# A change to a kernel

A Trainium2 kernel in Tile for eight cores. Each change is traced through the code before it is run; then its result is given, and at the end why.

## The inputs

From the reference program:

~~~python
D_MODEL = 1024
BATCH = 1
SEQ = 2048
DEPTH = 1
N_MIXERS = 3
NORM_EPS = 1e-6
NEG_INF = -1e30
RWKV_HEAD_DIM = 64
RWKV_HEADS = D_MODEL // RWKV_HEAD_DIM
DECAY_LORA = 64
ICLR_LORA = 64
VALUE_LORA = 32
GATE_LORA = 128
RWKV_GN_EPS = 64e-5
N_RWKV_LAYERS = len(range(0, DEPTH, N_MIXERS))
N_VRES = N_RWKV_LAYERS - 1
NSA_HEADS = 16
NSA_KV_GROUPS = 2
NSA_HEAD_DIM = D_MODEL // NSA_HEADS
CMP_BLOCK = 32
CMP_STRIDE = 16
CMP_HIDDEN = 256
SLC_BLOCK = 64
SLC_TOPK = 16
WINDOW = 512
Q_BLOCK = 128
FORCE_BONUS = 1e4
NSA_IN_DIM = NSA_HEADS * NSA_HEAD_DIM + 6 * NSA_KV_GROUPS * NSA_HEAD_DIM + 3 * NSA_HEADS
N_NSA_LAYERS = len(range(1, DEPTH, N_MIXERS))
GLA_HEADS = 4
GLA_KEY_DIM = D_MODEL // 2
GLA_VAL_DIM = D_MODEL
GLA_GATE_LORA = 16
GLA_TAU = 16.0
GLA_CHUNK = 64
GLA_NORM_EPS = 1e-5
GLA_IN_DIM = 2 * GLA_KEY_DIM + 2 * GLA_VAL_DIM + GLA_GATE_LORA
N_GLA_LAYERS = len(range(2, DEPTH, N_MIXERS))
D_FF = 2816
FFN_CONV = 3
~~~

The reference program's inputs, by name, type and shape, before any split over the cores:

~~~text
x: bfloat16 [1, 2048, 1024]
norm_g: bfloat16 [1, 4, 1024]
ffn_w_in: bfloat16 [1, 1024, 5632]
ffn_conv_w: bfloat16 [1, 3, 2816]
ffn_conv_b: bfloat16 [1, 2816]
ffn_w_out: bfloat16 [1, 2816, 1024]
rwkv_mu: bfloat16 [1, 6, 1024]
rwkv_w_rkv: bfloat16 [1, 3, 1024, 1024]
rwkv_w0: bfloat16 [1, 1024]
rwkv_w1: bfloat16 [1, 1024, 64]
rwkv_w2: bfloat16 [1, 64, 1024]
rwkv_a0: bfloat16 [1, 1024]
rwkv_a1: bfloat16 [1, 1024, 64]
rwkv_a2: bfloat16 [1, 64, 1024]
rwkv_g1: bfloat16 [1, 1024, 128]
rwkv_g2: bfloat16 [1, 128, 1024]
rwkv_k_k: bfloat16 [1, 1024]
rwkv_k_a: bfloat16 [1, 1024]
rwkv_r_k: bfloat16 [1, 16, 64]
rwkv_ln_w: bfloat16 [1, 1024]
rwkv_ln_b: bfloat16 [1, 1024]
rwkv_w_o: bfloat16 [1, 1024, 1024]
rwkv_v0: bfloat16 [0, 1024]
rwkv_v1: bfloat16 [0, 1024, 32]
rwkv_v2: bfloat16 [0, 32, 1024]
nsa_w_in: bfloat16 [0, 1024, 1840]
nsa_cmp_w1: bfloat16 [0, 2, 2048, 256]
nsa_cmp_b1: bfloat16 [0, 2, 256]
nsa_cmp_w2: bfloat16 [0, 2, 256, 64]
nsa_cmp_pe: bfloat16 [0, 2, 32, 64]
nsa_w_o: bfloat16 [0, 1024, 1024]
gla_w_in: bfloat16 [0, 1024, 3088]
gla_a_up: bfloat16 [0, 16, 512]
gla_a_bias: bfloat16 [0, 512]
gla_norm_w: bfloat16 [0, 256]
gla_w_o: bfloat16 [0, 1024, 1024]
~~~

## The kernel

This version passes the check below. Parts that the changes do not touch are left out, as marked.

~~~python
import math
import numpy as np
import ml_dtypes
import concourse.bass as bass
from concourse import mybir
from concourse.kernels.custom_comms.mesh import tile_mesh_allgather_device, tile_mesh_alltoall_device
BF = mybir.dt.bfloat16
F32 = mybir.dt.float32
AF = mybir.ActivationFunctionType
OP = mybir.AluOpType
AX = mybir.AxisListType
GROUPS = [list(range(8))]
D = 1024
NF = 22
EPS = 1e-6
# ... lines 16 to 18 left out
def _consts():
# ... lines 20 to 22 left out
    def add(name, m):
        nonlocal pos
        m = np.asarray(m, np.float32)
        assert m.shape[0] == 128
        cols[name] = (pos, pos + m.shape[1])
        pos += m.shape[1]
        mats.append(m)
# ... lines 30 to 41 left out
    add("tri", tri.reshape(128, 130))
    t = np.arange(64)
    add("maskL", np.concatenate([s[:, None] < t[None], s[:, None] <= t[None]], 1))
    i64 = (s[:, None] == t[None]).astype(np.float32)
    add("xinit", np.concatenate([i64, np.zeros((128, 448))], 1))
    add("nqinit", np.concatenate([i64, np.zeros((128, 64)), i64, np.zeros((128, 64))], 1))
    ii, jj = s[:, None], t[None]
    for b in (1, 2, 4, 8, 16, 32):
        m = (ii // (2 * b) == jj // (2 * b)) & ((ii // b) % 2 == 1) & ((jj // b) % 2 == 0)
# ... lines 51 to 64 stand in the diff
    add("hones", ho)
# ... lines 66 to 72 stand in the diff
    tab = np.zeros((8, 128, 9), np.float32)
    for r in range(8):
        if r:
            tab[r, :, r - 1] = 1
# ... lines 77 to 86 stand in the diff
        i64 = C["xinit"][:, 0:64]
        xt = keep.tile([128, 2, D], BF, name="xt")
        xh = keep.tile([1, D], BF, name="xh", tag="kxh")
        rtab = keep.tile([128, 9], F32, name="rtab")
        prow = keep.tile([96, 128], BF, name="prow")
        crow = keep.tile([88, 128], BF, name="crow")
        par = keep.tile([128, 96], F32, name="par")
        cpar = keep.tile([128, 88], F32, name="cpar")
        kas = keep.tile([128, 2, 8], F32, name="kas")
        ha0 = keep.tile([128, 8], F32, name="ha0")
        wl = keep.tile([128, 8, 256], BF, name="wl", tag="kwl")
        w2 = keep.tile([65, D], BF, name="w2", tag="kw2")
        a2 = keep.tile([128, D], BF, name="a2", tag="ka2")
        g2 = keep.tile([128, D], BF, name="g2")
        rhrk = keep.tile([128, 8, 2], BF, name="rhrk")
        small = keep.tile([128, 64], F32, name="small")
        epsn = keep.tile([128, 4], F32, name="epsn")
        x = ins["x"]
        S = nc.sync
        S.dma_start(out=xt[:], in_=x[0, bass.ds(pid * 256, 256), :].rearrange("(t p) d -> p t d", p=128))
        S.dma_start(out=cst[:], in_=cdram[:, :])
        S.dma_start(out=prow[0:48], in_=ins["rwkv_mu"][0].rearrange("c (k p) -> (c k) p", p=128))
        S.dma_start(out=prow[80:88], in_=ins["norm_g"][0, 0].rearrange("(k p) -> k p", p=128))
        S.dma_start(out=xh[:], in_=x[0, bass.ds((pid * 256 + 2047) % 2048, 1), :])
        S.dma_start(out=rtab[:], in_=tdram[bass.ds(pid, 1), :, :].rearrange("o p f -> (o p) f"))
        for n, nm in ((48, "rwkv_k_k"), (56, "rwkv_k_a"), (64, "rwkv_a0")):
            S.dma_start(out=prow[n:n + 8], in_=ins[nm][0].rearrange("(k p) -> k p", p=128))
        S.dma_start(out=prow[72:80], in_=ins["rwkv_r_k"][0].rearrange("(k h) n -> k (h n)", h=2))
        S.dma_start(out=prow[88:96], in_=ins["norm_g"][0, 2].rearrange("(k p) -> k p", p=128))
        S.dma_start(out=wl[:, :, 0:64], in_=ins["rwkv_w1"][0].rearrange("(k p) n -> p k n", p=128))
        S.dma_start(out=wl[:, :, 64:128], in_=ins["rwkv_a1"][0].rearrange("(k p) n -> p k n", p=128))
        S.dma_start(out=wl[:, :, 128:256], in_=ins["rwkv_g1"][0].rearrange("(k p) n -> p k n", p=128))
        S.dma_start(out=w2[0:64], in_=ins["rwkv_w2"][0])
        S.dma_start(out=w2[64:65], in_=ins["rwkv_w0"][0:1, :])
        S.dma_start(out=a2[64:128], in_=ins["rwkv_a2"][0])
        V.memset(epsn[:, 0:1], 64e-5)
        V.memset(epsn[:, 1:2], EPS)
        V.memset(epsn[:, 2:3], 15 * math.log(2.0))
        V.memset(epsn[:, 3:4], -0.5)
        w2pool_ctx = tc.sbuf_pool(name="wrkv", bufs=1, side="right")
        wpool = w2pool_ctx.__enter__()
        wrr = wpool.tile([128, 8, D], BF, name="wrr")
        wrk_ = wpool.tile([128, 8, D], BF, name="wrk_")
        wv = keep.tile([128, 8, D], BF, name="wv", tag="wvo")
        wr = [wrr, wrk_, wv]
        wsrc = ins["rwkv_w_rkv"][0].rearrange("c (k p) n -> c p k n", p=128)
        for c in (1, 2, 0):
            for q in range(2):
                S.dma_start(out=wr[c][:, 4 * q:4 * q + 4, :], in_=wsrc[c][:, 4 * q:4 * q + 4, :])
        S.dma_start(out=g2[:], in_=ins["rwkv_g2"][0])
        S.dma_start(out=crow[0:66], in_=ins["ffn_conv_w"][0].rearrange("s (f p) -> (s f) p", p=128))
        S.dma_start(out=crow[66:88], in_=ins["ffn_conv_b"][0].rearrange("(f p) -> f p", p=128))
        wos = ins["rwkv_w_o"][0].rearrange("(k p) n -> p k n", p=128)
        wis = ins["ffn_w_in"][0].rearrange("(k p) (j n) -> p k j n", p=128, j=2)
        p1ctx = tc.sbuf_pool(name="ph1", bufs=1)
        p1 = p1ctx.__enter__()
# ... lines 143 to 160 stand in the diff
        act(small[0:1, 60:61], small[0:1, 61:62], AF.Exp)
        MU, KK, KA, A0, RK, G0, G2 = 0, 48, 56, 64, 72, 80, 88
        def mu(c, k=None):
# ... lines 164 to 170 stand in the diff
            P.tensor_tensor(small[rows, 8 + t:9 + t], small[rows, 4 + t:5 + t], epsn[rows, 3:4], OP.pow)
        rh = p1.tile([1, 1], BF, name="rh")
        dg = p1.tile([128, 2, 128], BF, name="dg")
        pt = bank("sc", BF)
        T.transpose(pt[:, 0:96], prow[:], C["ident"][0:96, 0:96])
        V.tensor_copy(par[:], pt[:, 0:96])
        for t in range(2):
            V.tensor_scalar(dg[:, t], C["ident"], small[:, 8 + t:9 + t], None, OP.mult)
        V.tensor_tensor(rh[:], small[0:1, 10:11], rtab[0:1, 8:9], OP.mult)
        hp = bank("sc")
# ... lines 181 to 197 left out
        for c, a, b in ((1, 0, 64), (4, 64, 128), (5, 128, 256)):
            P.tensor_tensor(wlm[:, :, a:b], wl[:, :, a:b], mu(c).unsqueeze(2).broadcast_to([128, 8, b - a]), OP.mult)
        V.tensor_tensor(wld, wl[:], wlm, OP.subtract)
        for q in range(4):
            qs = slice(2 * q, 2 * q + 2)
            V.tensor_tensor(xx[:, qs], yT[:, qs, 1:257], yT[:, qs, 2:258], OP.subtract)
        for k in range(8):
            V.scalar_tensor_tensor(xmk[:, k], xx[:, k], mu(2, k), yT[:, k, 2:258], OP.mult, OP.add)
        V.tensor_scalar(kas[:, 0], par[:, KA:KA + 8], 0.5, None, OP.mult)
        V.tensor_scalar(kas[:, 1], par[:, KA:KA + 8], -0.5, 1.0, OP.mult, OP.add)
        V.tensor_scalar(ha0[:], par[:, A0:A0 + 8], 0.5, None, OP.mult)
        V.tensor_tensor(rhrk[:], par[:, RK:RK + 8].unsqueeze(2).broadcast_to([128, 8, 2]),
                        C["hones"].unsqueeze(1).broadcast_to([128, 8, 2]), OP.mult)
        for k in range(8):
            P.tensor_scalar(xmr[:, k], xx[:, k], mu(0, k), None, OP.mult)
        for q in range(2):
            qs = slice(4 * q, 4 * q + 4)
            V.tensor_tensor(xmr[:, qs], xmr[:, qs], yT[:, qs, 2:258], OP.add)
        for k in range(8):
            P.tensor_scalar(tmpv[:, k], xx[:, k], mu(3, k), None, OP.mult)
        def sw(ap, k8=True):
            return ap.rearrange("p k (t s n) -> p k t s n", t=2, s=2)
        for q in range(2):
            qs = slice(4 * q, 4 * q + 4)
            for e in range(2):
# ... lines 223 to 329 stand in the diff
            cum = bank("sc")
            cumv = cum[:, 0:260].rearrange("p (c n) -> p c n", c=4)
            for t in range(2):
                mm(cum[:, t * 130:t * 130 + 130], sigw[:, t, p * 128:p * 128 + 128], C["tri"])
            PR = pw.tile([128, 4, 65], BF, name="PR")
            PB = pw.tile([128, 4, 65], BF, name="PB")
            act(PR[:], cumv, AF.Exp, scale=EM)
            act(PB[:], cumv, AF.Exp, scale=-EM)
            act(PC[:, p], cumv[:, :, 0], AF.Exp, scale=-EM)
# ... lines 339 to 353 stand in the diff
            V.tensor_tensor(ar[:, 1], rs[:], PR[:, :, 1:65], OP.mult)
# ... lines 355 to 368 stand in the diff
                Lv = L[:].rearrange("p (c n) -> p c n", c=4)
# ... lines 370 to 391 stand in the diff
                uo = (c % 2) * 64
                vo = 64 - uo
                mm(rpv[uo:uo + 64, c // 2, 0], ar[:, 0, c, :], C["ident"])
            for c in range(4):
                uo = (c % 2) * 64
# ... lines 397 to 403 stand in the diff
            for i in range(2):
                for h in range(2):
# ... lines 406 to 412 stand in the diff
            def bc(nm):
                return C[nm].unsqueeze(1).broadcast_to([128, 8, 64])
            Tn = pw.tile([128, 8, 64], BF, name="Tn", bufs=4)
            Tt = pw.tile([128, 8, 64], BF, name="Tt", bufs=4)
            b, bv = ibank()
            for p, h, c, us, u in units(g):
                mm(bv[us, u], lts[us, p, h, c, 0:64], i64[us])
            V.tensor_tensor(Tn[:], bv, bc("m1"), OP.mult)
            for e in range(2):
                us = slice(e * 64, e * 64 + 64)
# ... lines 423 to 433 stand in the diff
                    mm(bv[us, u], Ym[us, u], Tt[us, u])
                act(Tt2[:], bv, AF.Copy)
                if lv != 32:
                    Tn2 = pw.tile([128, 8, 64], BF, name="Tn", bufs=4)
                    b, bv = ibank()
                    for p, h, c, us, u in units(g):
                        mm(bv[us, u], Tt[us, u], Ym[us, u])
# ... lines 441 to 446 stand in the diff
                gv = gp[:].rearrange("p (t j n) -> p t j n", t=2, j=2)
                for t in range(2):
                    for h in range(2):
                        for e in range(2):
# ... lines 451 to 461 stand in the diff
                    us = slice(e * 64, e * 64 + 64)
                    n = bank("L")
                    nv = n[:, 0:256].rearrange("p (t j n) -> p t j n", t=2, j=2)
                    nq.append(nv)
                    mm(n[:, 0:256], C["ident"], C["nqinit"], True, False)
                    for t in range(2):
                        c = 2 * t + e
                        for h in range(2):
                            hs = slice(h * 64, h * 64 + 64)
# ... lines 471 to 481 stand in the diff
                    hs = slice(h * 64, h * 64 + 64)
                    mm(Xv[hs, 0, 0:64], bkt[0:64, 0, hs], Gs[0:64, 0, hs], False, True)
                for c in range(4):
# ... lines 485 to 492 stand in the diff
                            mm(Xv[hs, c, :], NT[hs, c], Xh[hs, p, c - 1], False, True)
# ... lines 494 to 514 stand in the diff
        wip = wictx.__enter__()
        FQ = [(0, 6), (6, 12), (12, 17), (17, 22)]
        wiq = []
        def load_wi(pool, q, gate=None):
            f0, f1 = FQ[q]
            n = (f1 - f0) * 128
            w = pool.tile([128, 8, 2, n], BF, name=f"wi{q}")
            wiq.append(w)
            if gate is not None:
                V.tensor_copy(w[0:1, 0:8:2, :, 0], gate.rearrange("o (a b) -> o a b", b=2))
            for k in range(0, 8, 2):
                for j in range(2):
                    S.dma_start(out=w[:, k:k + 2, j], in_=wis[:, k:k + 2, j, f0 * 128:f1 * 128])
        payin = p1.tile([128, 8, 128], BF, name="payin")
        tile_mesh_alltoall_device(tc, payin[:], pay[:], replica_groups=GROUPS)
        So = p1.tile([128, 8, 64], BF, name="So")
        V.memset(So[:, 0], 0.0)
        V.tensor_copy(So[:, 1], payin[:, 0, 64:128])
        for r in range(1, 7):
            sp = bank("sc")
            for h in range(2):
                hs = slice(h * 64, h * 64 + 64)
                mm(sp[hs, 0:64], payin[hs, r, 0:64], So[hs, r])
# ... lines 538 to 543 stand in the diff
            for c in range(1, 4):
                for h in range(2):
                    hs = slice(h * 64, h * 64 + 64)
                    mm(qv[hs, c - 1], Xh[hs, p, c - 1, 0:64], Qt[hs, p, c])
            V.tensor_scalar(Qq[:, p, 1:4], qv, PC[:, p, 0:1], None, OP.mult)
            P.tensor_scalar(Qq[:, p, 0], Qt[:, p, 0], PC[:, p, 0:1], None, OP.mult)
        Gz = p1.tile([128, 2, D], BF, name="Gz", tag="xmr")
        Bz = p1.tile([128, 2, D], BF, name="Bz", tag="xmk")
        for t in range(2):
            V.tensor_tensor(Bz[:, t].rearrange("p (h n) -> p h n", h=16), vu[:, t].rearrange("p (h n) -> p h n", h=16),
                            bon[:, t].unsqueeze(2).broadcast_to([128, 16, 64]), OP.mult)
            V.tensor_tensor(Bz[:, t], Bz[:, t], lnb[:], OP.add)
            for hf in range(2):
                sl = slice(hf * 512, hf * 512 + 512)
# ... lines 558 to 562 left out
        yctx = tc.psum_pool(name="py", bufs=1, reuse_waits="tile")
        py = yctx.__enter__()
        psctx = tc.psum_pool(name="ps2", bufs=2, reuse_waits="tile")
        ps = psctx.__enter__()
# ... lines 567 to 569 left out
        for t in (1, 0):
            for h in range(2):
                mm(Y[t, h][:], zz[0:1, 0:128], zz[0:1, :], True, False)
                hs = slice(h * 64, h * 64 + 64)
                for p in range(8):
                    for e in range(2):
                        c = 2 * t + e
                        vo = 64 - e * 64
                        mm(Y[t, h][vo:vo + 64, p * 64:p * 64 + 64], lts[:, p, h, c, 64:128], HV[:, c, 2 * p + h, :], False, True)
                for p in range(8):
                    for e in range(2):
                        c = 2 * t + e
                        vo = 64 - e * 64
                        if c:
                            mm(Y[t, h][vo:vo + 64, p * 64:p * 64 + 64], Qt[hs, p, c], Xh[hs, p, c - 1, 64:128], False, True)
# ... lines 585 to 594 stand in the diff
        halo_in = keep.tile([128, 16], BF, name="halo_in")
        for t in (1, 0):
            for h in range(2):
                hs = slice(h * 64, h * 64 + 64)
                for p in range(8):
                    for e in range(2):
                        c = 2 * t + e
                        vo = 64 - e * 64
# ... lines 603 to 610 stand in the diff
                zv = pv(zb[:, t])
                V.tensor_tensor(zv, Y[t, h][:].rearrange("p (q n) -> p q n", q=8),
                                rstd[:, t, h].unsqueeze(2).broadcast_to([128, 8, 64]), OP.mult)
                V.tensor_tensor(zv, zv, pv(Gz[:, t]), OP.mult)
                V.tensor_tensor(zv, zv, pv(Bz[:, t]), OP.add)
            for q in range(2):
                zp = ps.tile([128, 512], F32, name="tr")
                for p4 in range(4):
                    p = 4 * q + p4
                    mm(zp[:, p4 * 128:p4 * 128 + 128], zb[:, t, p * 128:p * 128 + 128], C["perm"])
                zo = zT[:, 4 * q:4 * q + 4, t * 128:t * 128 + 128]
                if q:
                    V.tensor_copy(zo, zp[:].rearrange("p (a n) -> p a n", a=4))
                else:
                    act(zo, zp[:].rearrange("p (a n) -> p a n", a=4), AF.Copy)
            ops = []
            for hf in range(2):
                op = ps.tile([128, 512], F32, name="wo")
                ops.append(op)
                for k in range(8):
                    mm(op[:], zT[:, k, t * 128:t * 128 + 128], wo[:, k, hf * 512:hf * 512 + 512], k == 0, k == 7)
# ... lines 632 to 652 stand in the diff
                    i = tp[:, k4 * 128:k4 * 128 + 128]
                    if k4 % 2:
                        act(o, i, AF.Identity, scale=par[:, G2 + k:G2 + k + 1])
                    else:
                        V.tensor_scalar(o, i, par[:, G2 + k:G2 + k + 1], None, OP.mult)
            if t == 1:
                V.tensor_copy(halo_in[:].rearrange("p (k n) -> p k n", k=8), hnT[:, :, 256:258])
                tile_mesh_allgather_device(tc, halo_out[:], halo_in[:], "R P F -> S P R F", replica_groups=GROUPS)
        hsel = keep.tile([128, 16, 8], F32, name="hsel")
        V.tensor_tensor(hsel[:].rearrange("p f r -> p r f"), halo_out[:], rtab[:, 0:8].unsqueeze(2).broadcast_to([128, 8, 16]), OP.mult)
# ... lines 663 to 670 left out
        with tc.sbuf_pool(name="ffn", bufs=1, reuse_waits="tile") as fp, \
                tc.sbuf_pool(name="ffw", bufs=3, reuse_waits="tile") as fw, \
                tc.psum_pool(name="ps3", bufs=2, reuse_waits="tile") as ps:
# ... lines 674 to 682 left out
            for f in range(NF):
# ... lines 684 to 696 left out
                sl = fw.tile([128, 256], BF, name="sl")
# ... lines 698 to 700 left out
            evctx = tc.sbuf_pool(name="evp", bufs=1, side="right", reuse_waits="tile")
# ... lines 702 to 706 left out
            for t in range(2):
# ... lines 708 to 718 left out
                for hf in range(2):
                    sl = slice(hf * 512, hf * 512 + 512)
# ... lines 721 to 727 left out
~~~

## The check

Each version is built for the chip and then run in the instruction-level simulator with its race detector on. The run must end, and the outputs must be finite and agree with the reference within bounds. A version can fail by a data race, a semaphore race, a deadlock, NaN or inf, wrong values, a read of memory that it has not written, or a refusal by the build. The simulator fills memory that was never written with NaN and refuses most reads of bytes that still belong to an earlier tile. Tile gives a tile its slot at its first write; tiles of one tag take their slots in the order in which the code first writes them, while other ready work may be reordered; a deadlock over slots is found when the kernel is built.

## Change 1, to the kernel above

~~~diff
--- before.py
+++ after.py
@@ -51,14 +51,15 @@
         add(f"m{b}", m + i64)
     m = (ii // 2 == jj // 2) & (jj % 2 == 1) & (ii % 2 == 0)
     add("m1t", m + i64)
-    hs8 = np.zeros((128, 4, 8))
-    bs8 = np.zeros((128, 4, 128))
-    for i in range(4):
+    bs = np.zeros((128, 8, 128))
+    for p in range(8):
         for h in range(2):
-            hs8[h * 64:h * 64 + 64, i, 2 * i + h] = 1
-            bs8[2 * i + h, i, h * 64:h * 64 + 64] = 1
-    add("hs8", hs8.reshape(128, 32))
-    add("bs8", bs8.reshape(128, 512))
+            bs[2 * p + h, p, h * 64:h * 64 + 64] = 1
+    add("bs", bs.reshape(128, 1024))
+    pre = np.zeros((128, 2, 128))
+    pre[:64, 0, :64] = np.eye(64)
+    pre[64:, 1, :64] = np.eye(64)
+    add("pre", pre.reshape(128, 256))
     ho = np.zeros((128, 2))
     ho[:64, 0] = 1
     ho[64:, 1] = 1
@@ -66,7 +67,7 @@
     return np.concatenate(mats, 1).astype(ml_dtypes.bfloat16), cols
 def kernel(tc, ins, outs):
     nc = tc.nc
-    V, A, P, T = nc.vector, nc.scalar, nc.gpsimd, nc.tensor
+    A, T = nc.scalar, nc.tensor
     out = outs[0]
     cnp, ccols = _consts()
     cdram = nc.inline_tensor(cnp, name="consts")
@@ -77,10 +78,69 @@
             tab[r, :, 8] = 1
     tdram = nc.inline_tensor(tab, name="ranktab")
     pid = nc.sync.partition_id()
+    cost = {"pe": 0.0, "act": 0.0, "dve": 0.0, "pool": 0.0}
+    def fsz(ap):
+        n = 1
+        for d in ap.shape[1:]:
+            n *= d
+        return n
     def act(o, i, f, bias=0.0, scale=1.0, **kw):
+        cost["act"] += 0.1 + fsz(o) / 1200.0 + (0.09 if not isinstance(scale, float) else 0)
         return A.activation(o, i, f, bias=bias, scale=scale, **kw)
+    class Eng:
+        def __init__(self, e, name, base, per):
+            self.e, self.name, self.base, self.per = e, name, base, per
+        def __getattr__(self, n):
+            f = getattr(self.e, n)
+            def g(o, *a, **kw):
+                cost[self.name] += self.base + fsz(o) * self.per
+                return f(o, *a, **kw)
+            return g
+    V = Eng(nc.vector, "dve", 0.08, 0.0009)
+    P = Eng(nc.gpsimd, "pool", 0.1, 0.0018)
     def mm(o, l, r, start=True, stop=True):
+        c = max(0.03, fsz(r) / 2100.0)
+        if fsz(l) <= 64 and l.shape[0] <= 64:
+            c *= 0.55
+        cost["pe"] += c
         return T.matmul(o, l, r, start=start, stop=stop, skip_group_check=True)
+    class Sched:
+        def __init__(self):
+            self.streams, self.done = [], {}
+            self.t = 0.0
+            self.free = {"act": 0.0, "dve": 0.0, "pool": 0.0}
+        def add(self, name, prio, gen, deps=()):
+            self.streams.append([prio, name, gen, tuple(deps), 0.0])
+        def run(self):
+            while self.streams:
+                best = None
+                for st in self.streams:
+                    if any(d not in self.done for d in st[3]):
+                        continue
+                    rdy = max([st[4]] + [self.done[d] for d in st[3]])
+                    late = max(0.0, rdy - self.t)
+                    key = (0 if late <= 0.05 else late, st[0])
+                    if best is None or key < best[0]:
+                        best = (key, st, rdy)
+                _, st, rdy = best
+                for k in cost:
+                    cost[k] = 0.0
+                self.t = max(self.t, rdy)
+                try:
+                    lat = next(st[2]) or 0.0
+                    fin = False
+                except StopIteration:
+                    lat, fin = 0.0, True
+                self.t += cost["pe"]
+                r = self.t + 0.2
+                for k in self.free:
+                    if cost[k]:
+                        self.free[k] = max(self.free[k], r) + cost[k]
+                        r = max(r, self.free[k])
+                st[4] = r + 0.15 + lat
+                if fin:
+                    self.done[st[1]] = st[4]
+                    self.streams.remove(st)
     with tc.sbuf_pool(name="keep", bufs=1) as keep:
         cst = keep.tile([128, cnp.shape[1]], BF, name="cst")
         C = {k: cst[:, a:b] for k, (a, b) in ccols.items()}
@@ -143,18 +203,19 @@
         psctx = tc.psum_pool(name="ps", bufs=2)
         ps = psctx.__enter__()
         def bank(tag, dt=F32):
-            return ps.tile([128, 512 if dt == F32 else 1024], dt, name=tag, tag=tag)
+            tag = "X" if tag == "X" else "bk"
+            return ps.tile([128, 512 if dt == F32 else 1024], dt, name=tag, tag=tag, bufs=2 if tag == "X" else 6)
         b16 = p1.tile([128, 4, 2048], BF, name="b16", tag="b16")
-        b12 = p1.tile([128, 6160], BF, name="b12", tag="b12")
+        b12 = p1.tile([128, 6144], BF, name="b12", tag="b12")
         tmpv = b16[:, 0].rearrange("p (k n) -> p k n", k=8)
         wlm = b16[:, 1].rearrange("p (k n) -> p k n", k=8)
         wld = b16[:, 2].rearrange("p (k n) -> p k n", k=8)
         junk = b16[:, 3, 0:1024]
         junkv = b16[:, 3, 1024:2048]
-        junkh = p1.tile([1, D], BF, name="junkh")
+        junkh = b12[0:1, 4112:5136]
         yT = b12[:, 0:2064].rearrange("p (k n) -> p k n", k=8)
         xx = b12[:, 2064:4112].rearrange("p (k n) -> p k n", k=8)
-        xmv = b12[:, 4112:6160].rearrange("p (k n) -> p k n", k=8)
+        xmv = p1.tile([128, 8, 256], BF, name="xmv", tag="Qq")
         xmr = p1.tile([128, 8, 256], BF, name="xmr")
         xmk = p1.tile([128, 8, 256], BF, name="xmk")
         V.memset(small[:], 1.0)
@@ -164,7 +225,7 @@
             return par[:, MU + c * 8:MU + c * 8 + 8] if k is None else par[:, MU + c * 8 + k:MU + c * 8 + k + 1]
         act(junk, xt[:, 0], AF.Square, accum_out=small[:, 0:1])
         V.scalar_tensor_tensor(junkv, xt[:, 1], 1.0, xt[:, 1], OP.mult, OP.mult, accum_out=small[:, 1:2])
-        act(junkh[:], xh[:], AF.Square, accum_out=small[0:1, 2:3])
+        act(junkh, xh[:], AF.Square, accum_out=small[0:1, 2:3])
         for t in range(3):
             rows = slice(0, 1) if t == 2 else slice(0, 128)
             P.tensor_scalar(small[rows, 4 + t:5 + t], small[rows, t:t + 1], 1.0 / D, EPS, OP.mult, OP.add)
@@ -223,107 +284,124 @@
                 V.tensor_tensor(sw(xmv[:, qs])[:, :, :, 1 - e], sw(tmpv[:, qs])[:, :, :, e],
                                 sw(yT[:, qs, 2:258])[:, :, :, e], OP.add)
         xm = {"r": xmr, "k": xmk, "v": xmv}
+        sched = Sched()
         hw = p1.tile([65, 256], BF, name="hw")
+        haT = p1.tile([128, 256], BF, name="haT")
+        sigw = p1.tile([128, 2, D], BF, name="sigw")
+        tha = p1.tile([128, 8, 256], BF, name="tha")
+        sg = p1.tile([128, 256], BF, name="sg")
+        sgt = p1.tile([128, 256], BF, name="sgt")
         V.memset(hw[64:65], 1.0)
-        haT = p1.tile([128, 256], BF, name="haT")
         hps = bank("sc")
         for k in range(8):
             mm(hps[:, 0:256], wld[:, k, 0:128], yT[:, k, 2:258], k == 0, False)
             mm(hps[:, 0:256], wlm[:, k, 0:128], yT[:, k, 1:257], False, k == 7)
         act(hw[0:64], hps[0:64, 0:256], AF.Tanh)
         V.tensor_copy(haT[64:128], hps[64:128, 0:256])
-        sigw = p1.tile([128, 2, D], BF, name="sigw")
-        for t in range(2):
-            for hf in range(2):
-                zp = bank("L")
-                mm(zp[:], hw[:, t * 128:t * 128 + 128], w2[:, hf * 512:hf * 512 + 512])
-                sl = sigw[:, t, hf * 512:hf * 512 + 512]
-                act(sl, zp[:], AF.Tanh, scale=0.5)
-                V.tensor_scalar(sl, sl, 0.5, 0.5, OP.mult, OP.add)
-        tha = p1.tile([128, 8, 256], BF, name="tha")
-        for p in range(8):
-            zp = bank("inv")
-            mm(zp[:, 0:256], a2[64:128, p * 128:p * 128 + 128], haT[64:128])
-            act(tha[:, p], zp[:, 0:256], AF.Tanh, scale=0.5, bias=ha0[:, p:p + 1])
-        sg = p1.tile([128, 256], BF, name="sg")
         hps = bank("sc")
         for k in range(8):
             mm(hps[:, 0:256], wld[:, k, 128:256], yT[:, k, 2:258], k == 0, False)
             mm(hps[:, 0:256], wlm[:, k, 128:256], yT[:, k, 1:257], False, k == 7)
-        sgt = p1.tile([128, 256], BF, name="sgt")
         act(sgt[:], hps[:, 0:256], AF.Tanh, scale=0.5)
         sgv = sg[:].rearrange("p (t s n) -> p t s n", t=2, s=2)
         sgtv = sgt[:].rearrange("p (t s n) -> p t s n", t=2, s=2)
         for e in range(2):
             P.tensor_scalar(sgv[:, :, 1 - e], sgtv[:, :, e], 0.5, 0.5, OP.mult, OP.add)
+        def genLora():
+            for t in range(2):
+                for hf in range(2):
+                    zp = bank("L")
+                    mm(zp[:], hw[:, t * 128:t * 128 + 128], w2[:, hf * 512:hf * 512 + 512])
+                    sl = sigw[:, t, hf * 512:hf * 512 + 512]
+                    act(sl, zp[:], AF.Tanh, scale=0.5)
+                    V.tensor_scalar(sl, sl, 0.5, 0.5, OP.mult, OP.add)
+                    yield
+            for p2 in range(4):
+                zp = bank("inv")
+                for i in range(2):
+                    p = 2 * p2 + i
+                    mm(zp[:, i * 256:i * 256 + 256], a2[64:128, p * 128:p * 128 + 128], haT[64:128])
+                for i in range(2):
+                    p = 2 * p2 + i
+                    act(tha[:, p], zp[:, i * 256:i * 256 + 256], AF.Tanh, scale=0.5, bias=ha0[:, p:p + 1])
+                yield
         pwctx = tc.sbuf_pool(name="pw", bufs=2, side="right")
         pw = pwctx.__enter__()
-        KPS, KKB, RSB = {}, {}, {}
-        def stageK(b):
-            ssb = bank("L")
-            for i in range(4):
-                p = 4 * b + i
+        KPS, KKB = {}, {}
+        rsT = pw.tile([16, 256], BF, name="rsT", bufs=1)
+        def newton(y, x, tmp):
+            V.tensor_scalar(y.bitcast(mybir.dt.int32), x.bitcast(mybir.dt.int32), -0.5, 1597463007.0, OP.mult, OP.add)
+            for _ in range(3):
+                V.tensor_tensor(tmp, y, y, OP.mult)
+                V.tensor_tensor(tmp, tmp, x, OP.mult)
+                V.tensor_scalar(tmp, tmp, -0.5, 1.5, OP.mult, OP.add)
+                V.tensor_tensor(y, y, tmp, OP.mult)
+        def genK():
+            ssb = ps.tile([128, 512], F32, name="X", tag="X", bufs=2)
+            ssv = ssb[:, 0:32].rearrange("p (t h) -> p t h", t=2)
+            sqs = {}
+            def ssmm(p):
+                for t in range(2):
+                    mm(ssv[:, t, 2 * p:2 * p + 2], sqs[p][:, t * 128:t * 128 + 128], C["hones"])
+            for p in range(8):
                 kpj = bank("pj")
                 for k in range(8):
                     mm(kpj[:, 0:256], wr[1][:, k, p * 128:p * 128 + 128], xmk[:, k], k == 0, k == 7)
-                kkb = pw.tile([128, 256], BF, name="kkb", bufs=5)
+                kkb = pw.tile([128, 256], BF, name="kkb", bufs=8)
                 KKB[p] = kkb
                 act(kkb[:], kpj[:, 0:256], AF.Identity, scale=par[:, KK + p:KK + p + 1])
-                kf = pw.tile([128, 256], BF, name="kf")
+                kf = pw.tile([128, 256], BF, name="kf", tag="kkn")
                 P.tensor_scalar(kf[:], tha[:, p], kas[:, 0, p:p + 1], kas[:, 1, p:p + 1], OP.mult, OP.add)
-                kp = pw.tile([128, 4, 64], BF, name="kp", bufs=6)
+                kp = pw.tile([128, 4, 64], BF, name="kp", bufs=8)
                 KPS[p] = kp
                 V.tensor_tensor(kp[:].rearrange("p c n -> p (c n)"), kpj[:, 0:256], kf[:], OP.mult)
-                sq = pw.tile([128, 256], BF, name="sq")
+                sq = pw.tile([128, 256], BF, name="sq", tag="sq")
                 P.tensor_tensor(sq[:], kkb[:], kkb[:], OP.mult)
-                mm(ssb[0:8, 0:256], C["hs8"][:, 8 * i:8 * i + 8], sq[:], i == 0, i == 3)
-            sm = pw.tile([8, 256], F32, name="sm", bufs=1)
-            V.tensor_scalar(sm[:], ssb[0:8, 0:256], 1e-24, 2.0 ** 30, OP.max, OP.mult)
-            act(sm[:], sm[:], AF.Ln)
-            rsb = pw.tile([8, 256], BF, name="rsb")
-            act(rsb[:], sm[:], AF.Exp, scale=-0.5, bias=epsn[0:8, 2:3])
-            for i in range(4):
-                RSB[4 * b + i] = rsb
-        stageK(0)
+                sqs[p] = sq
+                yield
+                if p:
+                    ssmm(p - 1)
+            yield
+            ssmm(7)
+            nt = pw.tile([128, 3, 32], F32, name="nt", bufs=1)
+            V.tensor_scalar(nt[:, 0], ssb[:, 0:32], 1e-24, None, OP.max)
+            newton(nt[:, 1], nt[:, 0], nt[:, 2])
+            rst = pw.tile([128, 2, 16], BF, name="rst", bufs=1)
+            V.tensor_copy(rst[:].rearrange("p t h -> p (t h)"), nt[:, 1])
+            yield
+            tp = bank("sc", BF)
+            for t in range(2):
+                T.transpose(tp[0:16, t * 128:t * 128 + 128], rst[:, t], C["ident"])
+            V.tensor_copy(rsT[:], tp[0:16, 0:256])
         vu = p1.tile([128, 2, D], BF, name="vu")
         HV = p1.tile([128, 4, 16, 64], BF, name="HV")
         vmean = p1.tile([128, 2, 16], F32, name="vmean")
-        for t in range(2):
-            for hf in range(2):
-                vp = bank("pj")
-                for k in range(8):
-                    mm(vp[:], xm["v"][:, k, t * 128:t * 128 + 128], wr[2][:, k, hf * 512:hf * 512 + 512], k == 0, k == 7)
-                vs = vu[:, t, hf * 512:hf * 512 + 512]
-                act(vs, vp[:], AF.Copy)
-                mt = vmean[:, t, hf * 8:hf * 8 + 8]
-                V.tensor_reduce(mt, vp[:].rearrange("p (h n) -> p h n", h=8), AX.X, OP.add)
-                V.tensor_scalar(mt, mt, 1.0 / 64, None, OP.mult)
-                vpv = vp[:].rearrange("p (h n) -> p h n", h=8)
-                V.tensor_tensor(HV[0:64, 2 * t + 1, hf * 8:hf * 8 + 8, :], vpv[0:64],
-                                mt[0:64].unsqueeze(2).broadcast_to([64, 8, 64]), OP.subtract)
-                V.tensor_tensor(HV[64:128, 2 * t, hf * 8:hf * 8 + 8, :], vpv[64:128],
-                                mt[64:128].unsqueeze(2).broadcast_to([64, 8, 64]), OP.subtract)
-        wo = keep.tile([128, 8, D], BF, name="wo", tag="wvo")
-        for q in range(4):
-            S.dma_start(out=wo[:, 2 * q:2 * q + 2, :], in_=wos[:, 2 * q:2 * q + 2, :])
-        lnw = keep.tile([128, D], BF, name="lnw")
-        lnb = keep.tile([128, D], BF, name="lnb", tag="kw2")
-        rg1 = keep.tile([128, D], BF, name="rg1", tag="ka2")
-        rg3 = keep.tile([128, D], BF, name="rg3", tag="kxh")
-        S.dma_start(out=lnw[:], in_=ins["rwkv_ln_w"][0:1, :].broadcast_to([128, D]))
-        S.dma_start(out=lnb[:], in_=ins["rwkv_ln_b"][0:1, :].broadcast_to([128, D]))
-        S.dma_start(out=rg1[:], in_=ins["norm_g"][0, 1:2, :].broadcast_to([128, D]))
-        S.dma_start(out=rg3[:], in_=ins["norm_g"][0, 3:4, :].broadcast_to([128, D]))
+        def genV():
+            for t in range(2):
+                for hf in range(2):
+                    vp = bank("pj")
+                    for k in range(8):
+                        mm(vp[:], xm["v"][:, k, t * 128:t * 128 + 128], wr[2][:, k, hf * 512:hf * 512 + 512], k == 0, k == 7)
+                    vs = vu[:, t, hf * 512:hf * 512 + 512]
+                    act(vs, vp[:], AF.Copy)
+                    mt = vmean[:, t, hf * 8:hf * 8 + 8]
+                    V.tensor_reduce(mt, vp[:].rearrange("p (h n) -> p h n", h=8), AX.X, OP.add)
+                    V.tensor_scalar(mt, mt, 1.0 / 64, None, OP.mult)
+                    vpv = vp[:].rearrange("p (h n) -> p h n", h=8)
+                    V.tensor_tensor(HV[0:64, 2 * t + 1, hf * 8:hf * 8 + 8, :], vpv[0:64],
+                                    mt[0:64].unsqueeze(2).broadcast_to([64, 8, 64]), OP.subtract)
+                    V.tensor_tensor(HV[64:128, 2 * t, hf * 8:hf * 8 + 8, :], vpv[64:128],
+                                    mt[64:128].unsqueeze(2).broadcast_to([64, 8, 64]), OP.subtract)
+                    yield
         lts = p1.tile([128, 8, 2, 4, 128], BF, name="lts", tag="b16")
-        QX = p1.tile([128, 6160], BF, name="QX", tag="b12")
+        QX = p1.tile([128, 6144], BF, name="QX", tag="b12")
         Qt = QX[:, 0:2048].rearrange("p (q c n) -> p q c n", q=8, c=4)
         Xh = QX[:, 2048:5120].rearrange("p (q c n) -> p q c n", q=8, c=3)
-        Qq = p1.tile([128, 8, 4, 64], BF, name="Qq")
         pay = p1.tile([128, 8, 128], BF, name="pay")
         PC = p1.tile([128, 8, 4], F32, name="PC")
         bon = p1.tile([128, 2, 16], F32, name="bon")
         AR, BKT, RH = {}, {}, {}
-        def stageA(p):
+        def genA(p):
             rk = bank("pj")
             for k in range(8):
                 mm(rk[:, 0:256], wr[0][:, k, p * 128:p * 128 + 128], xmr[:, k], k == 0, k == 7)
@@ -339,15 +417,15 @@
             rs = pw.tile([128, 4, 64], BF, name="rs")
             act(rs[:].rearrange("p c n -> p (c n)"), rk[:, 0:256], AF.Copy)
             bcp = bank("sc")
-            mm(bcp[:, 0:256], C["bs8"][0:8, (p % 4) * 128:(p % 4) * 128 + 128], RSB[p][:])
-            kkn = pw.tile([128, 4, 64], BF, name="kkn")
+            mm(bcp[:, 0:256], C["bs"][0:16, p * 128:p * 128 + 128], rsT[:])
+            kkn = pw.tile([128, 4, 64], BF, name="kkn", tag="kkn")
             V.tensor_tensor(kkn[:].rearrange("p c n -> p (c n)"), bcp[:, 0:256], KKB[p][:], OP.mult)
             na = pw.tile([128, 256], BF, name="na")
             P.tensor_scalar(na[:], tha[:, p], -0.5, -0.5, OP.mult, OP.add)
             kp = KPS[p]
-            bt = pw.tile([128, 4, 64], BF, name="bt")
-            P.tensor_tensor(bt[:].rearrange("p c n -> p (c n)"), kkn[:].rearrange("p c n -> p (c n)"), na[:], OP.mult)
-            ar = pw.tile([128, 2, 4, 64], BF, name="ar", bufs=4)
+            bt = na[:].rearrange("p (c n) -> p c n", c=4)
+            P.tensor_tensor(na[:], kkn[:].rearrange("p c n -> p (c n)"), na[:], OP.mult)
+            ar = pw.tile([128, 2, 4, 64], BF, name="ar", bufs=6)
             AR[p] = ar
             bk = pw.tile([128, 2, 4, 64], BF, name="bk")
             V.tensor_tensor(ar[:, 0], kkn[:], PR[:, :, 0:64], OP.mult)
@@ -355,14 +433,12 @@
             def v4(ap):
                 return ap.rearrange("p (t s) n -> p t s n", t=2)
             V.tensor_tensor(bk[:, :, 1:3, :], v4(kp[:]), v4(PB[:, :, 1:65]), OP.mult)
-            V.tensor_tensor(bk[:, :, 0:4:3, :], v4(bt[:]), v4(PB[:, :, 1:65]), OP.mult)
-            rb = pw.tile([128, 256], BF, name="rb")
+            V.tensor_tensor(bk[:, :, 0:4:3, :], v4(bt), v4(PB[:, :, 1:65]), OP.mult)
+            pre = C["pre"].rearrange("p (s n) -> p s n", s=2).unsqueeze(1).broadcast_to([128, 4, 2, 128])
+            P.tensor_copy(lts[:, p].rearrange("p h (t s) n -> p (h t) s n", s=2), pre)
+            rb = pw.tile([128, 256], BF, name="rb", tag="sq")
             P.tensor_tensor(rb[:], rs[:].rearrange("p c n -> p (c n)"), kp[:].rearrange("p c n -> p (c n)"), OP.mult)
-            bp = bank("sc")
-            for c in range(4):
-                vo = 64 if c % 2 == 0 else 0
-                mm(bp[vo:vo + 64, 2 * (c // 2):2 * (c // 2) + 2], rb[:, c * 64:c * 64 + 64], rhrk[:, p])
-            V.tensor_copy(bon[:, :, 2 * p:2 * p + 2], bp[:, 0:4].rearrange("p (t h) -> p t h", t=2))
+            yield
             bkf = bk[:].rearrange("p t s n -> p t (s n)")
             for h in range(2):
                 L = bank("L")
@@ -370,22 +446,20 @@
                 hs = slice(h * 64, h * 64 + 64)
                 for c in range(4):
                     mm(Lv[:, c].rearrange("p (j n) -> p j n", j=2), bkf[hs, c // 2, (c % 2) * 128:(c % 2) * 128 + 128], ar[hs, :, c, :])
-                mb = C["maskL"].unsqueeze(1).broadcast_to([128, 4, 128])
-                if h == 0:
-                    V.tensor_tensor(lts[:, p, h], Lv, mb, OP.mult)
-                else:
-                    act(lts[:, p, h], Lv, AF.Copy)
-                    P.tensor_tensor(lts[:, p, h], lts[:, p, h], mb, OP.mult)
-            for e in range(2):
-                us = slice(e * 64, e * 64 + 64)
-                ap = lts[us, p, :, e::2, 0:64]
-                P.tensor_tensor(ap, ap, i64[us].unsqueeze(1).unsqueeze(1).broadcast_to([64, 2, 2, 64]), OP.add)
+                V.copy_predicated(lts[:, p, h], C["maskL"].bitcast(mybir.dt.int16).unsqueeze(1).broadcast_to([128, 4, 128]), Lv)
+            bp = bank("sc")
+            for c in range(4):
+                vo = 64 if c % 2 == 0 else 0
+                mm(bp[vo:vo + 64, 2 * (c // 2):2 * (c // 2) + 2], rb[:, c * 64:c * 64 + 64], rhrk[:, p])
+            V.tensor_copy(bon[:, :, 2 * p:2 * p + 2], bp[:, 0:4].rearrange("p (t h) -> p t h", t=2))
+            yield
             btp = bank("sc", BF)
             for c in range(4):
                 T.transpose(btp[:, c * 128:c * 128 + 128], bkf[:, c // 2, (c % 2) * 128:(c % 2) * 128 + 128], C["ident"])
-            bkt = pw.tile([128, 4, 128], BF, name="bkt", bufs=4)
+            bkt = pw.tile([128, 4, 128], BF, name="bkt", bufs=6)
             BKT[p] = bkt
             act(bkt[:].rearrange("p c n -> p (c n)"), btp[:, 0:512], AF.Copy)
+            yield
             rp = bank("pj")
             rpv = rp[:].rearrange("p (t j n) -> p t j n", t=2, j=2)
             for c in range(4):
@@ -397,7 +471,7 @@
                 vo = 64 - uo
                 for h in range(2):
                     mm(rpv[uo:uo + 64, c // 2, 1, h * 64:h * 64 + 64], lts[vo:vo + 64, p, h, c, 0:64], HV[vo:vo + 64, c, 2 * p + h, :])
-            rh0 = pw.tile([128, 2, 2, 128], BF, name="rh0", bufs=4)
+            rh0 = pw.tile([128, 2, 2, 128], BF, name="rh0", bufs=6)
             RH[p] = rh0
             act(rh0[:].rearrange("p t j n -> p (t j n)"), rp[:], AF.Copy)
         def units(g):
@@ -406,7 +480,7 @@
                     for t in range(2):
                         for e in range(2):
                             yield 2 * g + i, h, 2 * t + e, slice(e * 64, e * 64 + 64), (i * 2 + h) * 2 + t
-        def stageB(g):
+        def genB(g):
             def ibank():
                 b = bank("inv")
                 return b, b[:].rearrange("p (u n) -> p u n", u=8)
@@ -423,11 +497,13 @@
                 src = lts[us, 2 * g:2 * g + 2].rearrange("p i h c n -> p (i h c) n")[:, e::2, 0:64]
                 V.tensor_tensor(Tt[us], src, C["m1t"][us].unsqueeze(1).broadcast_to([64, 8, 64]), OP.mult)
             for lv in (2, 4, 8, 16, 32):
+                yield
                 b, bv = ibank()
                 for p, h, c, us, u in units(g):
                     mm(bv[us, u], lts[us, p, h, c, 0:64], Tn[us, u])
-                Ym = pw.tile([128, 8, 64], BF, name="Ym", bufs=3)
+                Ym = pw.tile([128, 8, 64], BF, name="Ym", bufs=2)
                 V.tensor_tensor(Ym[:], bv, bc(f"m{lv}"), OP.mult)
+                yield
                 Tt2 = pw.tile([128, 8, 64], BF, name="Tt", bufs=4)
                 b, bv = ibank()
                 for p, h, c, us, u in units(g):
@@ -441,6 +517,8 @@
                     act(Tn2[:], bv, AF.Copy)
                     Tn = Tn2
                 Tt = Tt2
+            yield
+            GS, NTS = {}, {}
             for i in range(2):
                 p = 2 * g + i
                 gp = bank("inv")
@@ -451,11 +529,16 @@
                             us = slice(e * 64, e * 64 + 64)
                             u = (i * 2 + h) * 2 + t
                             mm(gv[us, t, :, h * 64:h * 64 + 64], Tt[us, u], RH[p][us, t, :, h * 64:h * 64 + 64])
-                Gs = pw.tile([128, 2, 128], BF, name="Gs")
+                Gs = pw.tile([128, 2, 128], BF, name="Gs", bufs=4)
                 act(Gs[:], gv[:, :, 0], AF.Copy)
                 for e in range(2):
                     us = slice(e * 64, e * 64 + 64)
-                    V.tensor_copy(HV[us, e::2, 2 * p:2 * p + 2, :].rearrange("p t h n -> p t (h n)"), gv[us, :, 1])
+                    act(HV[us, e::2, 2 * p:2 * p + 2, :].rearrange("p t h n -> p t (h n)"), gv[us, :, 1], AF.Copy)
+                GS[i] = Gs
+            yield
+            for i in range(2):
+                p = 2 * g + i
+                Gs = GS[i]
                 bkt = BKT[p]
                 nq = []
                 for e in range(2):
@@ -471,11 +554,18 @@
                             if c:
                                 mm(nv[hs, t, 0], Gs[us, t, hs], bkt[us, c, hs], False, True)
                             mm(nv[hs, t, 1], Gs[us, t, hs], lts[us, p, h, c, 64:128], False, True)
-                NT = pw.tile([128, 4, 64], BF, name="NT")
+                NT = pw.tile([128, 4, 64], BF, name="NT", bufs=4)
                 for e in range(2):
                     act(NT[:, e::2], nq[e][:, :, 0], AF.Copy)
                     V.tensor_tensor(Qt[:, p, e::2], nq[e][:, :, 1], AR[p][:, 1, e::2], OP.add)
-                X = bank("sc")
+                NTS[i] = NT
+                yield
+            XV = {}
+            for i in range(2):
+                p = 2 * g + i
+                Gs, bkt = GS[i], BKT[p]
+                X = bank("X")
+                XV[i] = X[:].rearrange("p (c n) -> p c n", c=4)
                 Xv = X[:].rearrange("p (c n) -> p c n", c=4)
                 mm(X[:], C["ident"], C["xinit"], True, False)
                 for h in range(2):
@@ -485,8 +575,14 @@
                     for h in range(2):
                         hs = slice(h * 64, h * 64 + 64)
                         mm(Xv[hs, c, 64:128], bkt[:, c, hs], HV[:, c, 2 * p + h, :], False, True)
-                for c in range(1, 4):
-                    V.tensor_scalar(Xh[:, p, c - 1], Xv[:, c - 1], PC[:, p, c:c + 1], None, OP.mult)
+            for c in range(1, 4):
+                for i in range(2):
+                    p = 2 * g + i
+                    act(Xh[:, p, c - 1], XV[i][:, c - 1], AF.Identity, scale=PC[:, p, c:c + 1])
+                yield
+                for i in range(2):
+                    p = 2 * g + i
+                    Xv, NT = XV[i], NTS[i]
                     for h in range(2):
                         hs = slice(h * 64, h * 64 + 64)
                         if c < 3:
@@ -494,21 +590,32 @@
                         else:
                             mm(Xv[hs, c, 0:64], Xh[hs, p, c - 1, 0:64], NT[hs, c], False, True)
                             mm(Xv[hs, c, 64:128], NT[hs, c], Xh[hs, p, c - 1, 64:128], False, True)
-                V.tensor_scalar(pay[:, p, 0:64], Xv[:, 3, 0:64], PC[:, p, 0:1], None, OP.mult)
-                act(pay[:, p, 64:128], Xv[:, 3, 64:128], AF.Copy)
-        stageA(0)
-        stageA(1)
-        stageK(1)
-        stageA(2)
-        stageA(3)
-        stageB(0)
-        stageA(4)
-        stageA(5)
-        stageB(1)
-        stageA(6)
-        stageA(7)
-        stageB(2)
-        stageB(3)
+            for i in range(2):
+                p = 2 * g + i
+                V.tensor_scalar(pay[:, p, 0:64], XV[i][:, 3, 0:64], PC[:, p, 0:1], None, OP.mult)
+                act(pay[:, p, 64:128], XV[i][:, 3, 64:128], AF.Copy)
+        with tc.manual_schedule(engines={mybir.EngineType.PE, mybir.EngineType.Activation, mybir.EngineType.DVE, mybir.EngineType.Pool}):
+            sched.add("lora", 0, genLora())
+            sched.add("K", 1, genK())
+            sched.add("V", 2, genV())
+            for p in range(8):
+                deps = ["lora", "K", "V"] + ([f"A{p - 2}"] if p > 1 else []) + (["B0"] if p >= 6 else [])
+                sched.add(f"A{p}", 10 + 3 * p, genA(p), deps)
+            for g in range(4):
+                deps = [f"A{2 * g}", f"A{2 * g + 1}"] + ([f"B{g - 2}"] if g > 1 else [])
+                sched.add(f"B{g}", 12 + 6 * g, genB(g), deps)
+            sched.run()
+        wo = keep.tile([128, 8, D], BF, name="wo", tag="wvo")
+        for q in range(4):
+            S.dma_start(out=wo[:, 2 * q:2 * q + 2, :], in_=wos[:, 2 * q:2 * q + 2, :])
+        lnw = keep.tile([128, D], BF, name="lnw")
+        lnb = keep.tile([128, D], BF, name="lnb", tag="kw2")
+        rg1 = keep.tile([128, D], BF, name="rg1", tag="ka2")
+        rg3 = keep.tile([128, D], BF, name="rg3", tag="kxh")
+        S.dma_start(out=lnw[:], in_=ins["rwkv_ln_w"][0:1, :].broadcast_to([128, D]))
+        S.dma_start(out=lnb[:], in_=ins["rwkv_ln_b"][0:1, :].broadcast_to([128, D]))
+        S.dma_start(out=rg1[:], in_=ins["norm_g"][0, 1:2, :].broadcast_to([128, D]))
+        S.dma_start(out=rg3[:], in_=ins["norm_g"][0, 3:4, :].broadcast_to([128, D]))
         pwctx.__exit__(None, None, None)
         w2pool_ctx.__exit__(None, None, None)
         wictx = tc.sbuf_pool(name="wi", bufs=1, side="right", reuse_waits="tile")
@@ -538,6 +645,7 @@
             V.tensor_tensor(So[:, r + 1], sp[:, 0:64], payin[:, r, 64:128], OP.add)
         Sin = p1.tile([128, 8, 64], BF, name="Sin")
         tile_mesh_alltoall_device(tc, Sin[:], So[:], replica_groups=GROUPS)
+        Qq = p1.tile([128, 8, 4, 64], BF, name="Qq", tag="Qq")
         for p in range(8):
             qp = bank("sc")
             qv = qp[:, 0:192].rearrange("p (c n) -> p c n", c=3)
@@ -585,10 +693,11 @@
         load_wi(wip, 0, Sin[0:1, 0, 0:8])
         zb = p1.tile([128, 2, D], BF, name="zb", tag="sigw")
         hb = keep.tile([128, 2, D], F32, name="hb")
-        hn = p1.tile([128, 2, D], BF, name="hn")
+        hnb = QX[:, 5120:6144]
         hnT = keep.tile([128, 8, 258], BF, name="hnT")
         gv_ = p1.tile([128, 2, 2, 8], F32, name="gv_")
         rstd = p1.tile([128, 2, 2, 8], F32, name="rstd")
+        ntmp = p1.tile([128, 16], F32, name="ntmp")
         sqb = p1.tile([128, 512], BF, name="sqb")
         zT = p1.tile([128, 8, 256], BF, name="zT", tag="tha")
         halo_out = keep.tile([128, 8, 16], BF, name="halo_out")
@@ -603,8 +712,8 @@
                         mm(Y[t, h][vo:vo + 64, p * 64:p * 64 + 64], Qq[hs, p, c], Sin[hs, p], False, True)
                 act(sqb[:], Y[t, h][:], AF.Square)
                 V.tensor_reduce(gv_[:, t, h], sqb[:].rearrange("p (q n) -> p q n", q=8), AX.X, OP.add)
-            act(rstd[:, t], gv_[:, t], AF.Ln, scale=1.0 / 64, bias=epsn[:, 0:1])
-            act(rstd[:, t], rstd[:, t], AF.Exp, scale=-0.5)
+            V.tensor_scalar(gv_[:, t], gv_[:, t], 1.0 / 64, 64e-5, OP.mult, OP.add)
+            newton(rstd[:, t].rearrange("p h q -> p (h q)"), gv_[:, t].rearrange("p h q -> p (h q)"), ntmp[:])
             for h in range(2):
                 def pv(ap):
                     return ap.rearrange("p (q h n) -> p q h n", q=8, h=2)[:, :, h]
@@ -632,21 +741,21 @@
                 act(sqb[:], op[:], AF.Square, accum_out=small[:, 16 + hf:17 + hf])
             so = 16 + 8 * t
             V.tensor_tensor(small[:, so + 2:so + 3], small[:, 16:17], small[:, 17:18], OP.add)
-            act(small[:, so + 3:so + 4], small[:, so + 2:so + 3], AF.Ln, scale=1.0 / D, bias=epsn[:, 1:2])
-            act(small[:, so + 4:so + 5], small[:, so + 3:so + 4], AF.Exp, scale=-0.5)
+            P.tensor_scalar(small[:, so + 3:so + 4], small[:, so + 2:so + 3], 1.0 / D, EPS, OP.mult, OP.add)
+            P.tensor_tensor(small[:, so + 4:so + 5], small[:, so + 3:so + 4], epsn[:, 3:4], OP.pow)
             for hf in range(2):
                 sl = slice(hf * 512, hf * 512 + 512)
                 V.scalar_tensor_tensor(hb[:, t, sl], ops[hf][:], small[:, so + 4:so + 5], rg1[:, sl], OP.mult, OP.mult)
                 V.tensor_tensor(hb[:, t, sl], hb[:, t, sl], xt[:, t, sl], OP.add)
-            act(hn[:, t], hb[:, t], AF.Square, accum_out=small[:, so + 5:so + 6])
-            act(small[:, so + 6:so + 7], small[:, so + 5:so + 6], AF.Ln, scale=1.0 / D, bias=epsn[:, 1:2])
-            act(small[:, so + 7:so + 8], small[:, so + 6:so + 7], AF.Exp, scale=-0.5)
-            V.tensor_scalar(hn[:, t], hb[:, t], small[:, so + 7:so + 8], None, OP.mult)
+            act(hnb, hb[:, t], AF.Square, accum_out=small[:, so + 5:so + 6])
+            P.tensor_scalar(small[:, so + 6:so + 7], small[:, so + 5:so + 6], 1.0 / D, EPS, OP.mult, OP.add)
+            P.tensor_tensor(small[:, so + 7:so + 8], small[:, so + 6:so + 7], epsn[:, 3:4], OP.pow)
+            V.tensor_scalar(hnb, hb[:, t], small[:, so + 7:so + 8], None, OP.mult)
             for q in range(2):
                 tp = ps.tile([128, 1024], BF, name="tr")
                 for k4 in range(4):
                     k = 4 * q + k4
-                    T.transpose(tp[:, k4 * 128:k4 * 128 + 128], hn[:, t, k * 128:k * 128 + 128], C["ident"])
+                    T.transpose(tp[:, k4 * 128:k4 * 128 + 128], hnb[:, k * 128:k * 128 + 128], C["ident"])
                 for k4 in range(4):
                     k = 4 * q + k4
                     o = hnT[:, k, 2 + t * 128:130 + t * 128]
~~~

### Trace

1. Hunks in order.
 - Constants: `hs8`/`bs8` become `bs` (1024 columns) and `pre` (256).
 - `V`, `P` become `Eng` wrappers; `act` and `mm` add to `cost`; a `Sched` class orders generators.
 - PSUM: `bank` uses tag `X` (2 bufs) and `bk` (6).
 - `b12` is 6144 wide; `junkh` is a view of it; `xmv` has its own tile, tag `Qq`.
 - `hw`, `haT`, `sigw`, `tha`, `sg`, `sgt` are allocated together; the decay and `tha` code moves into `genLora`.
 - `stageK` becomes `genK` with a Newton reciprocal root, `rst`, `rsT`; `genV`, `genA`, `genB` follow, with new `pw` buffer counts.
 - `lts` is prefilled from `pre` and masked by `copy_predicated`.
 - Streams run under `tc.manual_schedule`; `wo`, `lnw`, `lnb`, `rg1`, `rg3` loads come after it.
 - `Qq` moves later; `hn` becomes `hnb` in `QX`; `ntmp` is new; Ln/Exp roots become Newton or `pow`.

2. Constants. `bs[2*p+h, p, h*64:...]` pairs with `rsT`, whose row is head 2p+h, because `ssv[:, t, 2 * p:2 * p + 2]` puts head 2p+h in column 2p+h of token half t. The matmul contracts 16 rows: `C["bs"][0:16, ...]` by `rsT[:]`, giving [128, 256]. It agrees.

3. PSUM: 2 `X` plus 6 `bk` is 8 banks of 2 KiB, the whole of PSUM. In `genK` sixteen matmuls with start write disjoint column pairs of one bank. The Trainium skill's PSUM page says the first-matmul flag clears bits and not data, and none of these accumulates, so the data stands.

4. `sq` has two slots. Trip p=0 writes sq0 and yields. Trip 1 writes sq1, yields, then `ssmm(0)`. Trip 2 reuses sq0's slot after its last reader was issued. Trip 7 leaves sq7 for the last `ssmm(7)`. It closes.

5. Prefill: the old code added `i64` on partitions e*64.. for c of parity e, columns 0:64. `pre[:64, 0, :64]` and `pre[64:, 1, :64]` put the same ones there. The mask `s < t` excludes the diagonal, so `copy_predicated` leaves them. bf16 1.0 read as int16 is nonzero. All its operands start at partition 0, and only `Lv` is in PSUM. GpSimd's copy touches SBUF only.

6. Does every stream depend on the streams whose tiles it reads? The adds are `sched.add("lora", 0, genLora())`, `sched.add("K", 1, genK())`, `sched.add("V", 2, genV())`. None of the three passes `deps`, so each has the default `()`.
 `genK` reads in its first segment `P.tensor_scalar(kf[:], tha[:, p], kas[:, 0, p:p + 1], kas[:, 1, p:p + 1], OP.mult, OP.add)`. The only writer of `tha` is `act(tha[:, p], zp[...], AF.Tanh, ...)` in `genLora`, in its second loop, after four yields of the `sigw` loop. `genV` reads `xmv` and `wr[2]`, both written before the streams start.

7. So does the scheduler issue K's first segment before the fifth segment of lora? Run it by hand.
 - Trip 1: t = 0, all three streams have rdy 0 and late 0; keys (0,0), (0,1), (0,2). lora runs its segment t=0, hf=0. PE cost is 512/2100 = 0.244, so `self.t` = 0.244 and r = 0.444. ACT costs 0.1 + 512/1200 = 0.527, so r = 0.971. DVE costs 0.08 + 0.461 = 0.541, so r = 1.512. `st[4] = r + 0.15 + lat` = 1.66.
 - Trip 2: lora's late is 1.66 - 0.244 = 1.42, above 0.05, so its key is (1.42, 0). K has rdy 0, key (0, 1). V has (0, 2). The smallest is K.
 - K's first segment is therefore issued: eight `kpj` matmuls, `kkb`, then `kf` from `tha[:, 0]`. lora has issued one of its four `sigw` segments and no write of `tha`.

8. Could something hold the read back? The generators trace instructions when `next` runs them, so the `kf` instruction is traced before any instruction that writes `tha`. A dependency tracker working from access history finds no earlier writer, hence no read-after-write edge; the later `act(tha[:, p], ...)` would instead have to follow the read. `manual_schedule` names Pool and Activation among its engines, so the traced order is the one meant to stand. An unseen earlier write is excluded: `tha` is created in a printed line just before these generators, after all left-out lines of that part. The tile has no slot until its first write, so the read is of a tile never written.

9. Does it recur? K's first segment costs about 8 x 256/2100 = 0.98 on PE, so t is about 1.22, lora's late about 0.44. K's next time lies beyond its own engine chain; V, still at rdy 0, goes next with 8 x 0.244 = 1.95. lora resumes after that. The first read, p=0, is already settled and cannot be repaired by later trips.

10. Remaining slots. At most one even and one odd A stream, and at most one even and one odd B stream, run at once, since A{p} waits for A{p-2} and B{g} for B{g-2}. `ar`, `bkt`, `rh0` have six buffers, and A6, A7 wait for `B0`, which releases two. `Gs` and `NT` need 2 per B, 4 in all, and have 4.
 `X` has two slots and each B holds both across three yields. Could B1 reach `X` while B0 holds them? B1 starts only after A3, whose four segments begin when A1 ends, the moment at which B0 may start if A0 is done; B1 also has the lower priority. The lag looks longer than B0's `X` window. An overlap is possible but not shown.

11. Other reuse. `lts` takes `b16`'s slot: `wld` and `wlm` are read by the `hps` matmuls before the streams. `Qq` takes `xmv`'s slot after `genV`. `wo` takes `wv`'s slot, also after `genV`. `hnb` lies at 5120:6144, clear of `Xh` at 2048:5120. `ntmp` is written by the first line of each Newton round.

12. Space. `pw` gains 5568 bytes, `cst` 1472, and `p1` loses about 6100 with `hn` and `junkh`. Growth is about 1 KiB net. Summing the printed tiles as if all stood at once gives about 210,600 bytes against about 208 KiB; a few tiles are unseen. No refusal is shown.

13. Weighing. The `X` overlap is a possibility only. The read of `tha[:, 0]` by `kf` before any write is fixed by the arithmetic of the second trip: `K` lacks a dependence on `lora`. It is met at the start of the streams. The forecast is a read of never-written memory; NaN would be its later trace if that read were let through.

Verdict before the run: it reads memory that it has not written, or goes out of bounds (chance of passing: 4 in 100).

### Result

The version read memory that it had not written, or went out of bounds.

~~~text
concourse.bass_interp.WorkerFailure: Worker process crashed during simulation: 1 (exit code 1), 2 (exit code 1), 3 (exit code 1), 4 (exit code 1), 5 (exit code 1), 6 (exit code 1), 7 (exit code 1), 8 (exit code 1)
Worker 1 raised RuntimeError: Attempt to read data for sbuf tensor tha_263 (id: 36) accessed memory that's uninitialized
(The other workers' errors are in this exception's `raised`, and on stderr.)
~~~

## Trying a fix

Steps 6 to 8 found this: `tha_263` (id 36) is the tile `tha` that `genK` reads for `kf`, and the K stream lacks a dependency on `lora`. Workers 1 to 8 run the same order. K must wait for lora; V reads nothing of it.

~~~diff
--- before.py
+++ after.py
@@ -597,5 +597,5 @@
         with tc.manual_schedule(engines={mybir.EngineType.PE, mybir.EngineType.Activation, mybir.EngineType.DVE, mybir.EngineType.Pool}):
             sched.add("lora", 0, genLora())
-            sched.add("K", 1, genK())
+            sched.add("K", 1, genK(), ("lora",))
             sched.add("V", 2, genV())
             for p in range(8):
~~~

K becomes eligible only once `lora` stands in `done`, so all eight `tha` writes are traced before the first `kf`. V has no dependency and lora none, so no cycle arises, and no tile grows. Every A stream already waits for all three. The modelled times shift, so the unproved gap between B0's and B1's `X` banks remains the main risk, with the space total and the numerics behind the first fault. These look smaller than the cure. Chance of passing: 82 in 100.

The patched version passed the check.

The run confirms that `("lora",)` cures the read, and the check then shows no second fault; the patched version was not run on a chip. It gives up the interleaving of `genK` with `genLora` in the traced order, and puts K behind the four `sigw` segments too, which only the A streams read. Moving the `tha` loop into a stream of its own, with K waiting for that one, would also put every write of `tha` ahead of `kf` and leave the `sigw` segments free of K; this was not tried.

## Why change 1 failed

The deciding rule comes from the code: generators emit in the order in which `run` picks them, and only `deps` guarantees an order between streams. With no earlier writer in the trace there is nothing for the read to wait for. Before the change the `tha` loop stood in straight-line code ahead of `stageK(0)`.

A chip would be harmed too, by the code's order: `kf` would be computed from whatever bytes lay in `tha`, and so `kp` would be wrong (not run).

The trace in hindsight. The forecast was right, and step 7 decided it: with lora ready at 1.66 against `self.t` = 0.244, K is chosen with key (0, 1).

Step 9's arithmetic holds too. The message bears out step 8's missing writer; step 12 leans on unseen tiles, and the patched version's pass shows that the build does not refuse the space.

The `X` overlap that step 10 left open was not touched by the patch, though the stream times shift with it. The pass shows no fault from it in the simulator.

To carry over. When straight-line code is split into generators that a cost-driven scheduler interleaves, check for each buffer that one stream writes and another reads that the reader's `deps` lead to the writer, directly or through other streams, as the B streams reach V through the A streams; a lower priority number does not order them.
